# A change to a kernel

A Trainium2 kernel in raw Bass. Each change is traced through the code before it is run; then its result is given, and at the end why.

## The inputs

From the reference program:

~~~python
D_MODEL = 1024
BATCH = 1
SEQ = 256
DEPTH = 2
DEC_BATCH = 1
DEC_SEQ = 64
PAST_LEN = 128
CHUNK = 64
H_A = 4
DK_A = 128
DV_A = 128
CONV_W = 4
H_B = 4
DH_B = 64
BAND_CHUNKS = 8
REL_CLIP = 128
H_C = 4
DK_C = 64
DV_C = 64
ROPE_BASE = 10000.0
D_FF = 2816
EPS = 1e-6
NEG_INF = -1e30
MIX_A = H_A * DV_A
MIX_B = H_B * DH_B
MIX_C = H_C * DV_C
MIX = MIX_A + MIX_B + MIX_C
CONV_DIM = 2 * H_A * DK_A + H_A * DV_A
BAND = BAND_CHUNKS * CHUNK
IN_SIZES = (CONV_DIM, MIX_A, H_A, H_A, MIX_B, MIX_B, MIX_B, H_C * DK_C, H_C * DK_C, MIX_C, MIX_C)
IN_COLS = sum(IN_SIZES)
kernel_name = "hybrid_streaming_encoder_step"
_drawn_inputs = setup_inputs
def setup_inputs(seed: int = 0) -> dict:
    key = jax.random.key(seed)
    ks = jax.random.split(key, 32)
    f32 = jnp.float32
    nrm = lambda k, shape, scale: jax.random.normal(k, shape, f32) * scale
    band_len = min(BAND, PAST_LEN)
    dt = jnp.exp(jax.random.uniform(ks[20], (DEPTH, H_A), f32, math.log(1e-3), math.log(1e-1)))
    return {
        "x_prompt": nrm(ks[0], (BATCH, SEQ, D_MODEL), 1.0),
        "x_sample": nrm(ks[1], (DEC_BATCH, DEC_SEQ, D_MODEL), 1.0),
        "state_gdn": nrm(ks[2], (DEPTH, DEC_BATCH, H_A, DK_A, DV_A), DK_A ** -0.5),
        "state_conv": nrm(ks[3], (DEPTH, DEC_BATCH, CONV_W - 1, CONV_DIM), 1.0),
        "cache_band_k": nrm(ks[4], (DEPTH, DEC_BATCH, band_len, H_B, DH_B), 1.0),
        "cache_band_v": nrm(ks[5], (DEPTH, DEC_BATCH, band_len, H_B, DH_B), 1.0),
        "state_ret": nrm(ks[6], (DEPTH, DEC_BATCH, H_C, DK_C, DV_C), 0.5),
        "norm_ffn1": 1.0 + nrm(ks[7], (DEPTH, D_MODEL), 0.02),
        "w_ffn1_gate": nrm(ks[8], (DEPTH, D_MODEL, D_FF), D_MODEL ** -0.5),
        "w_ffn1_up": nrm(ks[9], (DEPTH, D_MODEL, D_FF), D_MODEL ** -0.5),
        "w_ffn1_down": nrm(ks[10], (DEPTH, D_FF, D_MODEL), D_FF ** -0.5),
        "norm_mix": 1.0 + nrm(ks[11], (DEPTH, D_MODEL), 0.02),
        "w_in": nrm(ks[12], (DEPTH, D_MODEL, IN_COLS), D_MODEL ** -0.5),
        "conv_w": nrm(ks[13], (DEPTH, CONV_W, CONV_DIM), CONV_W ** -0.5),
        "a_log": jnp.log(jax.random.uniform(ks[14], (DEPTH, H_A), f32, 1.0, 16.0)),
        "dt_bias": dt + jnp.log(-jnp.expm1(-dt)),
        "gdn_norm": 1.0 + nrm(ks[15], (DEPTH, DV_A), 0.02),
        "rel_bias": nrm(ks[16], (DEPTH, H_B, 2 * REL_CLIP + 1), 0.1),
        "w_out": nrm(ks[17], (DEPTH, MIX, D_MODEL), MIX ** -0.5),
        "norm_ffn2": 1.0 + nrm(ks[18], (DEPTH, D_MODEL), 0.02),
        "w_ffn2_gate": nrm(ks[19], (DEPTH, D_MODEL, D_FF), D_MODEL ** -0.5),
        "w_ffn2_up": nrm(ks[21], (DEPTH, D_MODEL, D_FF), D_MODEL ** -0.5),
        "w_ffn2_down": nrm(ks[22], (DEPTH, D_FF, D_MODEL), D_FF ** -0.5),
        "norm_final": 1.0 + nrm(ks[23], (D_MODEL,), 0.02),
    }
def setup_inputs(seed=0):
    import zlib
    import numpy as np
    out = dict(_drawn_inputs(seed))
    spreads = {}
    factors = {'norm_ffn1': 3.756,
     'gdn_norm': 22.617,
     'rel_bias': 23.104,
     'norm_ffn2': 5.332,
     'norm_final': 8.48,
     'cache_band_k': 3.996,
     'cache_band_v': 3.036}
    for name, (base, spread) in spreads.items():
        noise = np.random.default_rng([zlib.crc32(name.encode()), seed]).standard_normal(out[name].shape)
        drawn = base * np.exp(spread * noise) if base else spread * noise
        out[name] = jnp.asarray(drawn.astype(out[name].dtype))
    for name, factor in factors.items():
        out[name] = (out[name] * factor).astype(out[name].dtype)
    return out
~~~

## The kernel

This version passes the check below. Parts that the changes do not touch are left out, as marked.

~~~python
from contextlib import ExitStack
import math
import numpy as np
import concourse.bass as bass
from concourse import mybir
F32 = mybir.dt.float32
F32R = mybir.dt.float32r
ACT = mybir.ActivationFunctionType
ALU = mybir.AluOpType
AX_X = mybir.AxisListType.X
P = 128
DEPTH, D_MODEL, D_FF = 2, 1024, 2816
SEQ, DEC = 256, 64
T = SEQ + DEC
# ... lines 15 to 17 left out
KD = D_MODEL // P
KF = D_FF // P
NJ = KF // 2
H = 4
CONV_W, CONV_DIM = 4, 1536
CB = CONV_DIM // P
IN_COLS = 3848
TAIL0 = 2048
REL = 257
PAD = CONV_W - 1
# ... lines 28 to 33 stand in the diff
U_FFN = 2 * NJ + 2 * KD
U_FFN1, U_IN, U_OUT, U_FFN2 = 0, U_FFN, U_FFN + 16, U_FFN + 20
UNITS = 2 * U_FFN + 20
# ... lines 37 to 42 stand in the diff
            + [("kb", 0, 2312), ("qb", 0, 2056), ("vb", 0, 2568), ("z", 0, 1536), ("z", 1, 1792),
# ... lines 44 to 84 stand in the diff
    for s in STEPS:
        if s[0] == "Z":
# ... lines 87 to 103 stand in the diff
def constants():
    i = np.arange(P)
    f = np.float32
    parts = {}
# ... lines 108 to 114 left out
    rot = np.zeros((P, P), f)
# ... lines 116 to 122 left out
    half = 32
# ... lines 124 to 134 left out
    for L in (128, 64):
# ... lines 136 to 139 left out
    at, n = {}, 0
    for k, v in parts.items():
        at[k] = (n, v.shape[1])
        n += v.shape[1]
    return np.concatenate(list(parts.values()), 1), at
def build(nc, x_prompt, x_sample, state_gdn, state_conv, cache_k, cache_v, state_ret, norm_ffn1, w_g1, w_u1, w_d1,
          norm_mix, w_in, conv_w, a_log, dt_bias, gdn_norm, rel_bias, w_out, norm_ffn2, w_g2, w_u2, w_d2,
          norm_final, consts, y_prompt, y_sample, p_gdn, p_conv, p_k, p_v, p_ret, s_gdn, s_conv, s_k, s_v, s_ret):
    _, CAT = constants()
    ctx = ExitStack()
    with ctx:
        def sb(name, shape, dt=F32):
            return ctx.enter_context(nc.sbuf_tensor(name, shape, dt))
        def sem(name):
            return ctx.enter_context(nc.semaphore(name))
# ... lines 155 to 157 left out
        hh = sb("hh", [P, KD, T], F32R)
        hl = sb("hl", [P, KD, T], F32R)
        raw = sb("raw", [P, RAW, SLOT])
        whi = sb("whi", [P, SPLIT, SLOT], F32R)
        wlo = sb("wlo", [P, SPLIT, SLOT], F32R)
        tmp = sb("tmp", [P, 8, CW])
        rstd = sb("rstd", [P, T])
        parrow = sb("parrow", [NPAR, P])
        par = sb("par", [P, NPAR])
        bias = sb("bias", [P, H, 256])
        ck = sb("ck", [P, 256])
        cv = sb("cv", [P, 256])
# ... lines 170 to 174 left out
        with ExitStack() as ffn:
            act_hi = ffn.enter_context(nc.sbuf_tensor("act_hi", [P, KF, T], F32R))
            act_lo = ffn.enter_context(nc.sbuf_tensor("act_lo", [P, KF, T], F32R))
            gs = ffn.enter_context(nc.sbuf_tensor("gs", [P, 2, T], F32))
            prod = ffn.enter_context(nc.sbuf_tensor("prod", [P, 2, T], F32))
        with ExitStack() as ends:
            tok = ends.enter_context(nc.sbuf_tensor("tok", [P, 3, D_MODEL], F32))
        with ExitStack() as shared:
            up = shared.enter_context(nc.sbuf_tensor("up", [P, 4, UPW], F32))
# ... lines 184 to 186 left out
        qkv = sb("qkv", [P, CB, CW])
        bq = sb("bq", [P, 2, T])
        bk = sb("bk", [P, 2, T])
        bv = sb("bv", [P, 2, T])
# ... lines 191 to 215 stand in the diff
        mx = sb("mx", [P, 3, 3])
# ... lines 217 to 229 stand in the diff
            return cst[0:rows, at:at + (cols or n)]
        landed = [sem(f"landed{i}") for i in range(RAW)]
        hi_done = sem("hi_done")
        lo_done = sem("lo_done")
        unit_used = sem("unit_used")
# ... lines 235 to 240 left out
        bias_loaded = sem("bias_loaded")
        stored = sem("stored")
# ... lines 243 to 249 stand in the diff
        filled = [sem(f"filled{i}") for i in range(4)]
        drained = [sem(f"drained{i}") for i in range(4)]
        for n in ("y_normed", "y_turned", "y_out", "y_stored"):
            S[n] = sem(n)
        cleared = [*map(S.get, names), *filled, *drained]
# ... lines 255 to 257 left out
        def small(key):
            return psum[:, 4 + USE[key][0], :]
# ... lines 260 to 265 left out
        def wait_filled(eng, key):
            k, n = USE[key]
            eng.wait_ge(filled[k], n + 1)
        def wait_drained(eng, key):
            k, n = USE[key]
            eng.wait_ge(drained[k], n + 1)
        class Engine:
            def __init__(self, eng, step):
                self.eng, self.step, self.counts = eng, step, {}
            def do(self, ins, name=None):
                name = name or self.step
                self.counts[name] = self.counts.get(name, 0) + 1
                ins.then_inc(S[name], 1)
                self.eng.wait_ge(S[name], self.counts[name])
            def drain(self, ins, key):
                k, n = USE[key]
                ins.then_inc(drained[k], 1)
                self.eng.wait_ge(drained[k], n + 1)
            def do_at(self, ins, s, value):
                ins.then_inc(s, 1)
                self.eng.wait_ge(s, value)
        def in_turn(eng, first, blocks, last, body):
            for n in range(first):
                body(n, 0)
            assert (blocks - first - last) % 2 == 0
            with eng.Fori(0, (blocks - first - last) // 2) as i:
                body(first, i)
# ... lines 293 to 298 stand in the diff
            def load(layer, u, i, src):
                sp.wait_ge(lo_done, layer * UNITS + 4 * i + u + 1)
                n = src.shape[1] * src.shape[2]
                dst = raw[:, u % RAW, 0:n].rearrange("p (k c) -> p k c", k=src.shape[1])
                sp.dma_start(dst, src).then_inc(landed[u % RAW], 16)
# ... lines 304 to 325 left out
        def _(pool):
# ... lines 327 to 336 left out
            with pool.Fori(0, DEPTH) as layer:
# ... lines 338 to 381 left out
                def store(dst, src):
                    nonlocal stores
                    pool.dma_start(dst, src).then_inc(stored, 16)
                    stores += 16
                one = bass.ds(layer, 1)
                for step in STEPS:
# ... lines 388 to 402 stand in the diff
                            store(w[one].rearrange("a e (t p) h d -> p (a e t) (h d)", p=P), src[:, 0:2, :])
                        for w, src in ((s_k, btk), (s_v, btv)):
                            store(w[one].rearrange("a e p h d -> (a e p) (h d)"), src[0:DEC, 2, :])
# ... lines 406 to 429 left out
        def _(pe):
            def products(layer, u, i, nk, nb, hi, lo, banks, k0=0, start=True, stop=True, before=None):
                pe.wait_ge(lo_done, layer * UNITS + 4 * i + u + 1 + RAW)
                s, width = u % SPLIT, nb * P
                for b in range(nb):
                    out = psum[:, banks[b], 0:T]
                    for k in range(nk):
                        if before and b == 0:
                            before(k)
                        at = k * width + b * P
                        wh, wl = whi[:, s, at:at + P], wlo[:, s, at:at + P]
                        pe.matmul(out, wh, hi[:, k0 + k, :], start=start and k == 0, stop=False)
                        pe.matmul(out, wh, lo[:, k0 + k, :], start=False, stop=False)
                        mm = pe.matmul(out, wl, hi[:, k0 + k, :], start=False, stop=stop and k == nk - 1)
                mm.then_inc(unit_used, 1)
            def input_ready(norm):
                return lambda k: pe.wait_ge(S["hl_done"], norm * KD + k + 1)
# ... lines 447 to 488 left out
            for k in range(KD):
                for t, (c0, _, L) in enumerate(TILES):
                    mm = turn(psum[:, k, c0:c0 + L], tok[0:L, t, k * P:(k + 1) * P])
                mm.then_inc(x_turned, 1)
            pe.wait_ge(x_in, 2 * KD)
            for k in range(KD):
                pe.wait_ge(x_in, 2 * k + 2)
                mm = pe.matmul(psum[:, 4, 0:T], C("ones"), tmp[:, k, 0:T], start=k == 0, stop=k == KD - 1)
            mm.then_inc(x_turned, 1)
            with pe.Fori(0, DEPTH) as layer:
# ... lines 499 to 501 left out
                open_bank(pe, ("par",))
                fill(turn(small(("par",))[:, 0:NPAR], parrow[:, :]), ("par",))
# ... lines 504 to 523 stand in the diff
                    if kind in ("sA", "sB", "pT", "oB"):
                        b, r = t // 2, slice(64 * (t % 2), 64 * (t % 2) + 64)
                    if kind == "ba":
                        pe.wait_ge(S["unit_out"], 5)
                        for n, (c0, _, L) in enumerate(TILES):
                            mm = turn(bank[0:L, 8 * n:8 * n + 8], baT[:, c0:c0 + L])
                        fill(mm, step)
                    elif kind == "ss":
                        pe.wait_ge(S["sq2_done"], t + 1)
                        fill(pe.matmul(bank[:, 0:CW], C("ones"), tmp[:, t, :], start=True, stop=True), step)
                    elif kind == "dcol":
                        pe.wait_ge(S["gates_done"], 1)
                        for n, (_, _, L) in enumerate(TILES):
                            mm = pe.matmul(bank[0:L, H * n:H * n + H], C("utri", L, L), gt[0:L, G, n, :],
# ... lines 538 to 556 left out
                    elif kind == "kt":
                        for h in range(H):
                            mm = turn(bank[0:L, h * P:(h + 1) * P], k(h))
                        fill(mm, step)
                    elif kind == "T1":
                        pe.wait_ge(S["tri_done"], t + 1)
                        for h in range(H):
                            mm = turn(bank[0:L, h * L:(h + 1) * L], Vt[0:L, h, 0:L])
                        fill(mm, step)
                    elif kind == "Y":
                        s = step[2]
                        if s == LEVELS[t][0]:
# ... lines 569 to 574 stand in the diff
                        wait_drained(pe, ("Y", t, s))
                        open_bank(pe, ("Zt", t, s))
                        heads(("Zt", t, s), L, L, lambda h: Ysb[0:L, h, 0:L], lambda h: Vt[0:L, h, 0:L])
# ... lines 578 to 602 left out
                    elif kind == "btok":
                        pe.wait_ge(S["unit_out"], 10)
                        for b in range(2):
                            turn(bank[0:L, b * P:(b + 1) * P], bk[:, b, c0:c0 + L])
                            mm = turn(bank[0:L, 256 + b * P:256 + (b + 1) * P], bv[:, b, c0:c0 + L])
                        fill(mm, step)
                    elif kind == "bkc":
                        pe.wait_ge(cache_loaded, (layer + 1) * 32)
                        pe.wait_ge(state_loaded, (layer + 1) * 32)
                        for b in range(2):
# ... lines 613 to 619 stand in the diff
                        fill(pe.matmul(bank[:, P:3 * P], bq[r, b, P:2 * P], bk[r, b, 0:2 * P], start=True, stop=True), step)
                    elif kind == "sB":
                        wait_drained(pe, ("bkc",))
# ... lines 623 to 707 left out
        def _(act):
            A = act.activation
            def split_hi(layer, u, i=0, width=SLOT):
                act.wait_ge(landed[u % RAW], (layer * (UNITS // RAW) + i + u // RAW + 1) * 16)
                act.wait_ge(unit_used, layer * UNITS + 4 * i + u + 1)
                ins = A(whi[:, u % SPLIT, 0:width], raw[:, u % RAW, 0:width], ACT.Copy)
                ins.then_inc(hi_done, 1)
                act.wait_ge(hi_done, layer * UNITS + 4 * i + u + 1)
# ... lines 716 to 720 left out
            def ffn(layer, u0, f, norm, me):
# ... lines 722 to 732 left out
                def down(n, i):
# ... lines 734 to 738 left out
                    at = bass.ds(2 * i + n, 1)
                    me.do_at(A(tmp[:, at, 0:T], xT[:, at, :], ACT.Square), S["sq_done"], SQ0[f] + 2 * i + n + 1)
                in_turn(act, 1, NJ, 0, gate_up)
                in_turn(act, 2, KD, 2, down)
            def apply_norm(norm, hf, me):
                for k in range(KD):
# ... lines 745 to 750 stand in the diff
            act.wait_ge(first_load, 48)
            n = 0
            for k in range(KD):
                act.wait_ge(x_turned, k + 1)
                for dst, src, f in ((xT[:, k, :], psum[:, k, 0:T], ACT.Copy), (tmp[:, k, 0:T], xT[:, k, :], ACT.Square)):
# ... lines 756 to 761 stand in the diff
            A(rstd[:, :], rstd[:, :], ACT.Exp, scale=-0.5).then_inc(x_in, 1)
            act.wait_ge(x_in, n + 2)
            with act.Fori(0, DEPTH) as layer:
# ... lines 765 to 767 left out
                split_hi(layer, 0)
                apply_norm(0, 0, me)
# ... lines 770 to 815 stand in the diff
                        me.do(A(ea[:, :], ea[:, :], ACT.Exp))
                        me.do(A(gt[:, AX], gt[:, AX], ACT.Ln, bias=C("ones")[:, 0:1]), "gates_act")
                    elif kind == "ss":
# ... lines 819 to 821 left out
                        if t >= 2:
                            act.wait_ge(S["qk_normed"], t - 1)
                        me.drain(A(rn[:, t % 2, :], small(step)[:, 0:CW], ACT.Ln, bias=C("eps")), step)
                        if t < 4:
                            me.do(A(rn[:, t % 2, :], rn[:, t % 2, :], ACT.Exp, bias=C("qscale"), scale=-0.5), "rn_done")
                        else:
                            me.do(A(rn[:, t % 2, :], rn[:, t % 2, :], ACT.Exp, scale=-0.5), "rn_done")
                    elif kind == "dcol":
# ... lines 830 to 839 stand in the diff
                        wait_filled(act, step)
                        for h in range(H):
                            ins = A(kt[0:L, h, :], small(step)[0:L, h * P:(h + 1) * P], ACT.Copy, scale=lm[0:L, h, L - 1:L])
                            me.drain(ins, step) if h == H - 1 else me.do(ins)
                    elif kind == "T1":
                        wait_filled(act, step)
                        me.drain(A(Vn[0:L, :, 0:L], wide(small(step))[0:L], ACT.Copy), step)
# ... lines 847 to 878 left out
                    elif kind == "pT":
                        wait_filled(act, step)
                        me.do(A(pT[:, 0:448], small(step)[:, 0:448], ACT.Copy))
                        me.drain(A(pT[0:DEC, 448:512], small(step)[0:DEC, 448:512], ACT.Copy), step)
                    elif kind == "oB":
                        wait_filled(act, step)
                        r = slice(64 * (t % 2), 64 * (t % 2) + 64)
# ... lines 886 to 893 stand in the diff
                                   ACT.Copy), step)
                    elif kind == "cm":
# ... lines 896 to 900 left out
                for d in range(4):
                    split_hi(layer, U_OUT + d + 1)
                    act.wait_ge(S["x_updated"], SQ_OUT + d + 1)
                    at = slice(2 * d, 2 * d + 2)
# ... lines 905 to 915 left out
        def _(dve):
            V = dve
            def split_lo(layer, u, i=0, width=SLOT):
                dve.wait_ge(hi_done, layer * UNITS + 4 * i + u + 1)
                s = u % SPLIT
                V.tensor_tensor(wlo[:, s, 0:width], raw[:, u % RAW, 0:width], whi[:, s, 0:width].bitcast(F32),
                                ALU.subtract).then_inc(lo_done, 1)
                dve.wait_ge(lo_done, layer * UNITS + 4 * i + u + 1 + RAW)
# ... lines 924 to 927 left out
                me.do(V.tensor_tensor(hl[:, k, :], tmp[:, k, 0:T], hh[:, k, :].bitcast(F32), ALU.subtract), "hl_done")
# ... lines 929 to 962 left out
            with dve.Fori(0, DEPTH) as layer:
# ... lines 964 to 966 left out
                wait_filled(dve, ("par",))
                me.drain(V.tensor_copy(par[:, :], small(("par",))[:, 0:NPAR]), ("par",))
                apply_norm(R_F1, me)
# ... lines 970 to 1010 stand in the diff
                        me.drain(V.tensor_copy(bac[0:DEC, 2, :], bank[0:DEC, 16:24]), step)
                        dve.wait_ge(gate_loaded, (layer + 1) * 32)
# ... lines 1013 to 1016 left out
                        me.do(V.tensor_tensor(gt[:, AX], gt[:, AX], gt[:, GX], ALU.max), "gates_in")
                        dve.wait_ge(S["gates_act"], 1)
# ... lines 1019 to 1024 left out
                        me.do(V.tensor_tensor(qkv[:, t, :], qkv[:, t, :], rn[:, t % 2, :], ALU.mult), "qk_normed")
                    elif kind == "dcol":
# ... lines 1027 to 1029 left out
                        me.drain(V.tensor_scalar(gt[0:DEC, ND, 2], bank[0:DEC, 8:12], -1.0, None, ALU.mult), step)
                        dve.wait_ge(S["ed_done"], 1)
                        me.do(V.scalar_tensor_tensor(gt[:, NBE], gt[:, BETA], -1.0, gt[:, ED], ALU.mult, ALU.mult))
                    elif kind == "vt":
                        wait_filled(dve, step)
                        for h in range(H):
                            ins = V.tensor_scalar(vb[0:L, h, :], bank[0:L, h * P:(h + 1) * P], gt[0:L, BETA, t, h:h + 1],
# ... lines 1037 to 1043 stand in the diff
                                                         gt[0:L, ND, t, h:h + 1], C("future", L, L), ALU.add, ALU.add)
                            me.drain(ins, step) if h == H - 1 else me.do(ins)
                    elif kind == "G":
                        dve.wait_ge(S["lm_done"], t + 1)
                        wait_filled(dve, step)
                        me.drain(V.tensor_tensor(U[0:L, :, 0:L], wide(bank)[0:L], lm[0:L, :, 0:L], ALU.mult), step)
                        wait_filled(dve, ("Bb", t))
                        me.drain(V.tensor_tensor(U[0:L, :, 0:L], wide(small(("Bb", t)))[0:L], U[0:L, :, 0:L], ALU.mult),
                                 ("Bb", t))
                    elif kind == "QK":
                        wait_filled(dve, step)
                        me.drain(V.tensor_tensor(aT[0:L, :, 0:L], wide(bank)[0:L], lm[0:L, :, 0:L], ALU.mult), step)
                        if t:
                            q = qkv[:, 0:H, p0:p0 + L]
                            me.do(V.tensor_tensor(q, q, eD[:, :, 0:L], ALU.mult), "qs_done")
                        me.do(V.tensor_tensor(Vt[0:L, :, 0:L], U[0:L, :, 0:L], mask("level1"), ALU.mult))
                        me.do(V.tensor_tensor(Vt[0:L, :, 0:L], mask("ident"), Vt[0:L, :, 0:L], ALU.subtract))
# ... lines 1061 to 1066 stand in the diff
                        me.drain(V.tensor_tensor(Vt[0:L, :, 0:L], Vt[0:L, :, 0:L], wide(small(("Zt", t, s)))[0:L],
# ... lines 1068 to 1075 stand in the diff
                            ins = V.scalar_tensor_tensor(vb[0:L, h, :], bank[0:L, h * P:(h + 1) * P],
                                                         gt[0:L, NBE, t, h:h + 1], vb[0:L, h, :], ALU.mult, ALU.add)
                            me.drain(ins, step) if h == H - 1 else me.do(ins)
                    elif kind == "Su":
                        wait_filled(dve, step)
                        state = pS if t < 2 else sS
                        if t == 0:
# ... lines 1083 to 1089 stand in the diff
                        dve.wait_ge(S["gn_done"], NORMED.index(step) + 1)
                        dve.wait_ge(S["z_done"], 1)
                        dst = tmp[:, 0:H, c0:c0 + L]
# ... lines 1093 to 1095 left out
                    elif kind == "sA":
                        if t:
                            wait_filled(dve, ("pT", t - 1))
# ... lines 1099 to 1184 left out
def kernel(**inputs):
# ... lines 1186 to 1192 left out
    for name, a in arrays.items():
        args.append(nc.dram_tensor(name, a.shape, mybir.dt.from_np(a.dtype), kind="ExternalInput").ap())
    for i, shape in enumerate(_OUTS):
        args.append(nc.dram_tensor(f"out_{i}", shape, F32, kind="ExternalOutput").ap())
# ... lines 1197 to 1199 left out
~~~

## The check

Each version is built for the chip and then run in the instruction-level simulator with its race detector on. The run must end, and the outputs must be finite and agree with the reference within bounds. A version can fail by a data race, a semaphore race, a deadlock, NaN or inf, wrong values, a read of memory that it has not written, or a refusal by the build. The simulator fills memory that was never written with NaN and refuses most reads of bytes that still belong to an earlier tile.

## Change 1, to the kernel above

~~~diff
--- before.py
+++ after.py
@@ -28,6 +28,7 @@
 UPW = PAD + SEQ + PAD + DEC
 CW = UPW - PAD
 TILES = [(0, 0, 128), (128, 128, 128), (256, 256 + PAD, 64)]
+LN_EXP = "natural_log_exp_and_others"
 RAW, SPLIT = 4, 2
 SLOT = 2048
 DOWN_K = KF // 2
@@ -37,6 +38,7 @@
 assert UNITS % RAW == 0
 R_F1, R_MIX, R_F2, R_CONV, R_GDN, R_STATE, R_FINAL = 0, 8, 16, 24, 72, 73, 109
 NPAR = 117
+BUFFERS = ("vb", "kt", "aT", "Vt", "U", "Us", "Vn", "Ysb", "lm")
 PAR_LOADS = 7
 IN_UNITS = ([("conv", i, 256 * i) for i in range(4)] + [("tail", 0, TAIL0)]
             + [("conv", i, 256 * i) for i in (4, 5)]
@@ -44,41 +46,48 @@
                ("qc", 0, 2824), ("kc", 0, 3080), ("vc", 0, 3336), ("gc", 0, 3592)])
 CONV_UNIT = [0, 1, 2, 3, 5, 6]
 LEVELS = {t: [s for s in (2, 4, 8, 16, 32, 64) if s < L] for t, (_, _, L) in enumerate(TILES)}
+def weave(a, b):
+    out, done = [], 0
+    for i, x in enumerate(a):
+        out.append(x)
+        while done < len(b) and done * len(a) < (i + 1) * len(b):
+            out.append(b[done])
+            done += 1
+    return out + b[done:]
+def unit_steps(n, silu=()):
+    parts = [("part", n, i) for i in range(2 if IN_UNITS[n][0] == "tail" else 4)]
+    return [("hi", n + 1), *parts[:1], ("lo", n + 1), *parts[1:-1], *silu, *parts[-1:], ("out", n)]
 def mix_steps():
-    def tile_steps(t):
-        yield from (("vt", t), ("D", t), ("Bb", t), ("G", t), ("QK", t), ("kt", t), ("T1", t))
-        for s in LEVELS[t]:
-            yield ("Y", t, s)
-            yield ("Z", t, s)
-        if t:
-            yield ("kS", t)
-        yield from (("vn", t), ("o", t), ("Su", t), ("on", t))
-    chain = [s for t in range(3) for s in tile_steps(t)]
-    fill = [("unit", 8), ("unit", 9), ("btok", 0), ("btok", 1), ("btok", 2), ("bkc",), ("lc",)]
-    for h in range(H):
-        fill += [("sA", h), ("sB", h), ("pT", h), ("oB", h)]
-        if h % 2:
-            fill += [("unit", 10 + h // 2)]
-    fill += [("zs",), ("unit", 12), ("unit", 13), ("rot", 0), ("rot", 1), ("unit", 14), ("rot", 2), ("rot", 3),
-             ("unit", 15), ("gs",)]
-    for t in range(3):
-        fill += [("ctok", t), ("cqk", t), ("oC", t), ("R", t)]
-    fill += [("cm", 0), ("cv", 0), ("cm", 1), ("cv", 1)]
-    steps = [("unit", n) for n in range(7)] + [("ba",), ("unit", 7)] + [("ss", i) for i in range(8)] + [("dcol",)]
-    done = 0
-    for i, s in enumerate(chain):
-        if s[0] == "on" and ("zs",) not in steps:
-            while fill[done] != ("zs",):
-                steps.append(fill[done])
-                done += 1
-            steps.append(fill[done])
-            done += 1
-        steps.append(s)
-        while done < len(fill) and done * len(chain) < (i + 1) * len(fill):
-            steps.append(fill[done])
-            done += 1
-    return steps + fill[done:]
+    def levels(t):
+        return [[("Y", t, s), ("Z", t, s)] for s in LEVELS[t]]
+    def units(*ns):
+        return [s for n in ns for s in unit_steps(n)]
+    steps, pairs = [], 0
+    for n in range(7):
+        conv = n in CONV_UNIT
+        steps += unit_steps(n, [("silu", pairs - 1)] if pairs and conv else [])
+        if conv:
+            steps += [("conv", pairs)]
+            pairs += 1
+    steps += weave([("silu", pairs - 1), ("ba",)] + [("ss", i) for i in range(4)] + [("dcol",), ("vt", 0), ("vt", 1)]
+                   + [("ss", i) for i in range(4, 8)], units(7, 8, 9))
+    chain = [(kind, t) for kind in ("D", "Bb", "G", "QK", "kt", "T1") for t in range(2)]
+    for a, b in zip(levels(0), levels(1)):
+        chain += [a[0], b[0], a[1], b[1]]
+    heads = [(kind, h) for h in range(H) for kind in ("sA", "sB", "pT", "oB")]
+    steps += weave(chain, [("btok", 0), ("btok", 1), ("btok", 2), ("bkc",)] + weave(heads, units(10, 11))
+                   + [("lc",), ("zs",)])
+    state_chain = [(kind, t) for t in range(2) for kind in ("kS", "vn", "o", "Su", "on") if (kind, t) != ("kS", 0)]
+    inverse = [(kind, 2) for kind in ("vt", "D", "Bb", "G", "QK", "kt", "T1")] + [s for pair in levels(2) for s in pair]
+    retention = [(kind, t) for t in range(3) for kind in ("ctok", "cqk", "oC", "R")]
+    steps += weave(weave(inverse, state_chain) + [(kind, 2) for kind in ("kS", "vn", "o", "Su", "on")],
+                   units(12) + [("rot", 0), ("rot", 1)] + units(13) + [("rot", 2), ("rot", 3)] + units(14)
+                   + weave(retention, units(15) + [("gs",)]) + [("cm", 0), ("cv", 0), ("cm", 1), ("cv", 1)])
+    return steps
 STEPS = mix_steps()
+NO_BANK = ("hi", "lo", "part", "out", "conv", "silu", "zs", "gs")
+PER_TILE = ("vt", "D", "Bb", "G", "QK", "kt", "T1", "Y", "Z", "kS", "vn", "o", "Su", "on", "btok", "ctok", "cqk", "oC",
+            "R")
 def small_uses():
     yield ("par",)
     yield ("stat", 0)
@@ -87,17 +96,14 @@
             yield ("Zt",) + s[1:]
             if s[2] != LEVELS[s[1]][-1]:
                 yield s
-        elif s[0] not in ("unit", "zs", "gs"):
+        elif s[0] not in NO_BANK:
             yield s
     yield ("stat", 1)
     yield ("stat", 2)
 NORMED = [s for s in STEPS if s[0] in ("on", "cv")]
-LEVEL_DONE = {}
-for _t in range(3):
-    for _s in LEVELS[_t][:-1]:
-        LEVEL_DONE[_t, _s] = len(LEVEL_DONE) + 1
+LEVEL_DONE = {s[1:]: i + 1 for i, s in enumerate(s for s in STEPS if s[0] == "Z" and s[2] != LEVELS[s[1]][-1])}
 assert STEPS.index(("bkc",)) < min(STEPS.index(("kS", 2)), STEPS.index(("oC", 2)))
-assert STEPS.index(("oB", H - 1)) < STEPS.index(("unit", 12))
+assert STEPS.index(("oB", H - 1)) < STEPS.index(("out", 12))
 SQ0, SQ_OUT = (0, 12), 8
 STORES = 10
 USE = {key: (i % 4, i // 4) for i, key in enumerate(small_uses())}
@@ -191,25 +197,25 @@
         gc = sb("gc", [P, 2, T])
         lastc = sb("lastc", [P, 2, PAD, CB])
         lastr = parrow[0:2 * PAD * CB, :]
-        baT = sb("baT", [8, T])
         bac = sb("bac", [P, 3, 8])
         gt = sb("gt", [P, 8, 3, H])
         GX, AX, RX, G, BETA, ND, ED, NBE = range(8)
-        ug = sb("ug", [P, H, P])
-        bi = sb("bi", [P, H, P])
         rn = sb("rn", [P, 2, CW])
-        vb = sb("vb", [P, H, P])
-        kt = sb("kt", [P, H, P])
-        lm = sb("lm", [P, H, P])
-        eD = sb("eD", [P, H, P])
-        edl = sb("edl", [P, H])
-        aT = sb("aT", [P, H, P])
-        U = sb("U", [P, H, P])
-        Us = sb("Us", [P, H, P])
-        Vt = sb("Vt", [P, H, P])
-        Vn = sb("Vn", [P, H, P])
-        Ysb = sb("Ysb", [P, H, P])
-        vn = sb("vn", [P, H, P])
+        edl = sb("edl", [P, 3, H])
+        def square(buf, at=0, n=P):
+            return buf.rearrange("p h l -> p (h l)")[:, at:at + H * n].rearrange("p (h l) -> p h l", h=H)
+        B = []
+        for t in range(2):
+            names = "vb kt aT Vt U Us Vn" + (" Ysb lm" if t else "")
+            B.append({n: sb(f"{n}{t}", [P, H, P])[:, :, :] for n in names.split()})
+        B[0]["lm"], B[0]["Ysb"] = square(tmp[:, 0:4, :]), square(tmp[:, 0:4, :], H * P)
+        half = H * DEC
+        B.append(dict(U=square(B[1]["U"], 0, DEC), Us=square(B[1]["U"], half, DEC), Vn=square(B[1]["Us"], 0, DEC),
+                      Ysb=square(B[1]["Us"], half, DEC), lm=square(B[1]["lm"], 0, DEC),
+                      aT=square(B[1]["lm"], half, DEC), vb=B[1]["Vn"], kt=B[1]["Ysb"], Vt=square(rn[:, :, :], 0, DEC)))
+        eD = square(tmp[:, 6:8, :])
+        vn = B[0]["U"]
+        osq, rno = (B[0][n].rearrange("p h l -> p (h l)") for n in ("Us", "Vn"))
         pS = sb("pS", [P, H, P])
         pR = sb("pR", [P, 2, 64])
         prob = sb("prob", [P, 2 * T])
@@ -217,13 +223,12 @@
         pT = sb("pT", [P, 512])
         btk = sb("btk", [P, 3, 256])
         btv = sb("btv", [P, 3, 256])
-        kcT = sb("kcT", [P, 2, P])
+        kcT = ck[:, :].rearrange("p (b t) -> p b t", b=2)
         ctk, ctv = ck, cv
         aC = pT[:, :].rearrange("p (h l) -> p h l", h=H)
         oC = prob[:, :].rearrange("p (b l) -> p b l", b=2)
-        osq = sb("osq", [P, 512])
         rsc = sb("rsc", [P, T])
-        rno = sb("rno", [P, 512])
+        baT = rsc[0:8, :]
         psum = ctx.enter_context(nc.psum_tensor("psum", [P, 8, 512], F32))
         def C(name, rows=P, cols=None):
             at, n = CAT[name]
@@ -243,7 +248,7 @@
         layer_open = sem("layer_open")
         arrived = sem("arrived")
         names = ("gate_silu product act_hi_done act_lo_done x_updated sq_done rstd_done hf_done hh_done hl_done "
-                 "unit_out conv_done silu_done sq2_done rn_done qk_normed gates_in gates_act gates_done spread ed_done "
+                 "unit_out conv_even conv_odd silu_done sq2_done rn_done qk_normed gates_in gates_act gates_done spread ed_done "
                  "eD_done lm_done tri_done level_done qs_done z_done gc_done gn_done gated maxima exps probs "
                  "rope_done upper_half qd_done oc_sq bias_masked opening act_step dve_step pool_step").split()
         S = {n: sem(n) for n in names}
@@ -293,6 +298,19 @@
                 body(first + 1, i)
             for n in range(blocks - last, blocks):
                 body(n, 0)
+        def convolve(eng, me, i, c, done):
+            b, src = 2 * i + c, up[:, 2 * (i % 2) + c, :]
+            state = par[:, R_STATE:R_STATE + PAD * CB].rearrange("p (r b) -> p b r", r=PAD)
+            me.do(eng.tensor_copy(src[:, PAD + SEQ:PAD + SEQ + PAD], state[:, b, :]))
+            for s, end in enumerate((PAD + SEQ, UPW)):
+                me.do(eng.tensor_copy(lastc[:, s, :, b], src[:, end - PAD:end]))
+            for j in range(CONV_W):
+                w = par[:, R_CONV + j * CB + b:R_CONV + j * CB + b + 1]
+                if j == 0:
+                    me.do(eng.tensor_scalar(qkv[:, b, :], src[:, 0:CW], w, None, ALU.mult))
+                else:
+                    me.do(eng.scalar_tensor_tensor(qkv[:, b, :], src[:, j:j + CW], w, qkv[:, b, :], ALU.mult, ALU.add),
+                          done if j == CONV_W - 1 else None)
         block = ctx.enter_context(nc.Block())
         @block.sync
         def _(sp):
@@ -388,15 +406,22 @@
                     if step[0] == "D":
                         t = step[1]
                         L = TILES[t][2]
-                        if t == 0:
-                            pool.wait_ge(S["gates_done"], 1)
-                        else:
-                            wait_drained(pool, ("Bb", t - 1))
+                        ug, bi = B[t]["Us"], B[t]["Vn"]
+                        pool.wait_ge(S["gates_done"], 1)
+                        if t == 2:
+                            wait_drained(pool, ("Zt", 1, LEVELS[1][-1]))
                         for h in range(H):
                             me.do(pool.tensor_scalar(ug[0:L, h, 0:L], C("utri", L, L), gt[0:L, G, t, h:h + 1], None,
                                                      ALU.mult))
                             me.do(pool.tensor_scalar(bi[0:L, h, 0:L], C("ident", L, L), gt[0:L, BETA, t, h:h + 1],
                                                      None, ALU.mult), "spread" if h == H - 1 else None)
+                    elif step[0] == "conv":
+                        i = step[1]
+                        pool.wait_ge(S["unit_out"], CONV_UNIT[i] + 1)
+                        if i == 0:
+                            me.do(pool.memset(up[:, 1, 0:PAD], 0.0))
+                            me.do(pool.memset(up[:, 3, 0:PAD], 0.0))
+                        convolve(pool, me, i, 1, "conv_odd")
                     elif step == ("btok", 2):
                         wait_drained(pool, step)
                         for w, src in ((p_k, btk), (p_v, btv)):
@@ -504,20 +529,34 @@
                 ffn_products(layer, U_FFN1, 0, 0)
                 for step in STEPS:
                     kind, t = step[0], (step[1] if len(step) > 1 else None)
-                    if kind == "unit":
-                        if t >= 2:
-                            pe.wait_ge(S["unit_out"], t - 1)
+                    if kind == "part":
+                        part, s = step[2], (U_IN + t) % SPLIT
+                        if part == 0:
+                            pe.wait_ge(lo_done, layer * UNITS + U_IN + t + 1 + RAW)
+                            if t >= 2:
+                                pe.wait_ge(S["unit_out"], t - 1)
                         nb = 1 if IN_UNITS[t][0] == "tail" else 2
-                        products(layer, U_IN + t, 0, KD, nb, hh, hl, (2 * (t % 2), 2 * (t % 2) + 1),
-                                 before=None if t else input_ready(1))
-                        continue
-                    if kind in ("zs", "gs"):
+                        b, k0 = part // 2, part % 2 * (KD // 2)
+                        out = psum[:, 2 * (t % 2) + b, 0:T]
+                        for k in range(k0, k0 + KD // 2):
+                            if t == 0 and b == 0:
+                                pe.wait_ge(S["hl_done"], KD + k + 1)
+                            at = (k * nb + b) * P
+                            wh, wl = whi[:, s, at:at + P], wlo[:, s, at:at + P]
+                            pe.matmul(out, wh, hh[:, k, :], start=k == 0, stop=False)
+                            pe.matmul(out, wh, hl[:, k, :], start=False, stop=False)
+                            mm = pe.matmul(out, wl, hh[:, k, :], start=False, stop=k == KD - 1)
+                        if part == 2 * nb - 1:
+                            mm.then_inc(unit_used, 1)
+                    if kind in NO_BANK:
                         continue
                     if kind != "Z":
                         open_bank(pe, step)
                         bank = small(step)
-                    if kind not in ("ba", "ss", "dcol", "bkc", "lc", "sA", "sB", "pT", "oB", "rot", "cm", "cv"):
+                    if kind in PER_TILE:
                         c0, p0, L = TILES[t]
+                        vb, kt, aT, Vt, U, Us, Vn, Ysb, lm = map(B[t].get, BUFFERS)
+                        ug, bi = Us, Vn
                         q = lambda h: qkv[:, h, p0:p0 + L]
                         k = lambda h: qkv[:, H + h, p0:p0 + L]
                         state, rstate = (pS, pR) if t < 2 else (sS, sR)
@@ -569,6 +608,8 @@
                             wait_drained(pe, ("T1", t))
                         else:
                             pe.wait_ge(S["level_done"], LEVEL_DONE[t, s // 2])
+                            wait_drained(pe, ("Zt", t, s // 2))
+                            wait_drained(pe, ("Z", t, s // 2))
                         heads(step, L, L, lambda h: Us[0:L, h, 0:L], lambda h: Vn[0:L, h, 0:L])
                     elif kind == "Z":
                         s = step[2]
@@ -613,7 +654,8 @@
                             mm = turn(bank[:, b * P:(b + 1) * P], ck[:, b * P:(b + 1) * P])
                         fill(mm, step)
                     elif kind == "lc":
-                        pe.wait_ge(S["conv_done"], 6)
+                        pe.wait_ge(S["conv_even"], 6)
+                        pe.wait_ge(S["conv_odd"], 6)
                         fill(turn(bank[0:2 * PAD * CB, 0:P], lastc[:, :, :, :].rearrange("p s r b -> p (s r b)")), step)
                     elif kind == "sA":
                         pe.matmul(bank[:, 0:P], bq[r, b, 0:P], bk[r, b, 0:P], start=True, stop=True)
@@ -745,6 +787,7 @@
                     act.wait_ge(S["hf_done"], hf * KD + k + 1)
                     me.do(A(hh[:, k, :], tmp[:, k, 0:T], ACT.Copy), "hh_done")
             def statistics(i, me):
+                act.preload_act_table_set(LN_EXP)
                 key = ("stat", i)
                 wait_filled(act, key)
                 rsqrt(rstd[:, :], small(key)[:, 0:T], 1.0 / D_MODEL, me, key, "rstd_done")
@@ -756,6 +799,7 @@
                     A(dst, src, f).then_inc(x_in, 1)
                     n += 1
                     act.wait_ge(x_in, n)
+            act.preload_act_table_set(LN_EXP)
             act.wait_ge(x_turned, KD + 1)
             A(rstd[:, :], psum[:, 4, 0:T], ACT.Ln, bias=C("eps"), scale=1.0 / D_MODEL).then_inc(x_in, 1)
             act.wait_ge(x_in, n + 1)
@@ -770,46 +814,42 @@
                 ffn(layer, U_FFN1, 0, 0, me)
                 statistics(0, me)
                 apply_norm(1, 1, me)
-                silu_pairs = 0
-                def conv_silu():
-                    nonlocal silu_pairs
-                    act.wait_ge(S["conv_done"], silu_pairs + 1)
-                    pair = qkv[:, 2 * silu_pairs:2 * silu_pairs + 2, :]
-                    me.do(A(pair, pair, ACT.Silu), "silu_done")
-                    silu_pairs += 1
                 for step in STEPS:
                     kind, t = step[0], (step[1] if len(step) > 1 else None)
-                    if kind not in ("unit", "zs", "gs", "ba", "ss", "dcol", "bkc", "lc", "sA", "sB", "pT", "oB", "rot",
-                                    "cm", "cv"):
+                    if kind in PER_TILE:
                         c0, p0, L = TILES[t]
+                        vb, kt, aT, Vt, U, Us, Vn, Ysb, lm = map(B[t].get, BUFFERS)
                         wide = lambda x: x[:, 0:H * L].rearrange("p (h l) -> p h l", h=H)
-                    if kind == "unit":
-                        if t < 15:
-                            split_hi(layer, U_IN + t + 1, 0, KD * P if IN_UNITS[t + 1][0] == "tail" else SLOT)
-                        else:
-                            split_hi(layer, U_OUT)
-                        if t < 7 and t - 1 in CONV_UNIT:
-                            conv_silu()
+                    if kind == "hi":
+                        tail = t < len(IN_UNITS) and IN_UNITS[t][0] == "tail"
+                        split_hi(layer, U_IN + t, 0, KD * P if tail else SLOT)
+                    elif kind == "silu":
+                        act.wait_ge(S["conv_even"], t + 1)
+                        act.wait_ge(S["conv_odd"], t + 1)
+                        me.do(A(qkv[:, 2 * t:2 * t + 2, :], qkv[:, 2 * t:2 * t + 2, :], ACT.Silu), "silu_done")
+                    elif kind == "out":
                         wait_products(layer, U_IN + t)
                         what, i, _ = IN_UNITS[t]
                         src = psum[:, 2 * (t % 2):2 * (t % 2) + 2, 0:T]
                         if what == "conv":
                             slot = 2 * (i % 2)
                             if i >= 2:
-                                act.wait_ge(S["conv_done"], i - 1)
+                                act.wait_ge(S["conv_even"], i - 1)
+                                act.wait_ge(S["conv_odd"], i - 1)
                             me.do(A(up[:, slot:slot + 2, PAD:PAD + SEQ], src[:, :, 0:SEQ], ACT.Copy))
                             me.do(A(up[:, slot:slot + 2, PAD + SEQ + PAD:UPW], src[:, :, SEQ:T], ACT.Copy), "unit_out")
                         elif what == "tail":
                             me.do(A(baT[:, :], src[0:8, 0, :], ACT.Copy), "unit_out")
                         else:
                             if what == "z":
-                                act.wait_ge(S["conv_done"], 6)
+                                act.wait_ge(S["conv_even"], 6)
+                                act.wait_ge(S["conv_odd"], 6)
                                 dst = z[:, 2 * i:2 * i + 2, :]
                             else:
                                 dst = dict(qb=bq, kb=bk, vb=bv, qc=bq, kc=bk, vc=bv, gc=gc)[what][:, :, :]
                             me.do(A(dst, src, ACT.Copy), "unit_out")
                     elif kind == "ba":
-                        conv_silu()
+                        act.preload_act_table_set(LN_EXP)
                         act.wait_ge(S["gates_in"], 1)
                         me.do(A(gt[:, AX], gt[:, AX], ACT.Exp, scale=-1.0))
                         me.do(A(gt[:, BETA], bac[:, :, 0:H], ACT.Exp, scale=-1.0))
@@ -830,10 +870,12 @@
                         wait_drained(act, step)
                         me.do(A(gt[:, ED], gt[:, ND], ACT.Exp, scale=-1.0), "ed_done")
                     elif kind == "D":
+                        wait_filled(act, step)
                         if t:
-                            wait_drained(act, ("Su", t - 1))
-                        wait_filled(act, step)
-                        me.do(A(eD[:, :, 0:L], wide(small(step)), ACT.Exp), "eD_done")
+                            if t == 2:
+                                act.wait_ge(S["qs_done"], 1)
+                            me.do(A(edl[:, t, :], wide(small(step))[:, :, L - 1], ACT.Exp))
+                            me.do(A(eD[:, :, 0:L], wide(small(step)), ACT.Exp), "eD_done")
                         wait_drained(act, step)
                         me.do(A(lm[0:L, :, 0:L], lm[0:L, :, 0:L], ACT.Exp), "lm_done")
                     elif kind == "kt":
@@ -886,8 +928,10 @@
                         me.drain(A(tmp[r, 4 + t // 2, 0:T], small(step)[r, 0:T], ACT.Copy), step)
                     elif kind == "zs":
                         me.do(A(z[:, :, :], z[:, :, :], ACT.Silu), "z_done")
+                        act.preload_act_table_set(LN_EXP)
                     elif kind == "gs":
                         me.do(A(gc[:, :, :], gc[:, :, :], ACT.Silu), "gc_done")
+                        act.preload_act_table_set(LN_EXP)
                     elif kind == "oC":
                         wait_filled(act, step)
                         me.drain(A(oC[:, :, c0:c0 + L], small(step)[:, 0:256].rearrange("p (b l) -> p b l", b=2)[:, :, 0:L],
@@ -970,41 +1014,25 @@
                 ffn(layer, U_FFN1, 0, me)
                 dve.wait_ge(S["rstd_done"], 1)
                 apply_norm(R_MIX, me)
-                me.do(V.memset(up[:, :, 0:PAD], 0.0))
+                me.do(V.memset(up[:, 0, 0:PAD], 0.0))
+                me.do(V.memset(up[:, 2, 0:PAD], 0.0))
                 me.do(V.memset(bac[:, :, :], 0.0))
                 me.do(V.memset(gt[:, ND], 0.0))
                 me.do(V.memset(mx[:, :, :], 1.0))
                 for step in STEPS:
                     kind, t = step[0], (step[1] if len(step) > 1 else None)
                     bank = small(step) if step in USE else None
-                    if kind not in ("unit", "zs", "gs", "ba", "ss", "dcol", "bkc", "lc", "sA", "sB", "pT", "oB", "rot",
-                                    "cm", "cv"):
+                    if kind in PER_TILE:
                         c0, p0, L = TILES[t]
+                        vb, kt, aT, Vt, U, Us, Vn, Ysb, lm = map(B[t].get, BUFFERS)
                         wide = lambda x: x[:, 0:H * L].rearrange("p (h l) -> p h l", h=H)
                         mask = lambda name: C(name, L, L)[:, None, :].to_broadcast([L, H, L])
-                    if kind == "unit":
-                        if t < 15:
-                            split_lo(layer, U_IN + t + 1, 0, KD * P if IN_UNITS[t + 1][0] == "tail" else SLOT)
-                        else:
-                            split_lo(layer, U_OUT)
-                        what, i, _ = IN_UNITS[t]
-                        if what == "conv":
-                            dve.wait_ge(S["unit_out"], t + 1)
-                            slot = 2 * (i % 2)
-                            state = par[:, R_STATE:R_STATE + PAD * CB].rearrange("p (r b) -> p b r", r=PAD)
-                            me.do(V.tensor_copy(up[:, slot:slot + 2, PAD + SEQ:PAD + SEQ + PAD],
-                                                state[:, 2 * i:2 * i + 2, :]))
-                            for s, end in enumerate((PAD + SEQ, UPW)):
-                                me.do(V.tensor_copy(lastc[:, s, :, 2 * i:2 * i + 2].rearrange("p r b -> p b r"),
-                                                    up[:, slot:slot + 2, end - PAD:end]))
-                            for c in range(2):
-                                b = 2 * i + c
-                                w = lambda j: par[:, R_CONV + j * CB + b:R_CONV + j * CB + b + 1]
-                                me.do(V.tensor_scalar(qkv[:, b, :], up[:, slot + c, 0:CW], w(0), None, ALU.mult))
-                                for j in range(1, CONV_W):
-                                    me.do(V.scalar_tensor_tensor(qkv[:, b, :], up[:, slot + c, j:j + CW], w(j),
-                                                                 qkv[:, b, :], ALU.mult, ALU.add),
-                                          "conv_done" if c and j == CONV_W - 1 else None)
+                    if kind == "lo":
+                        tail = t < len(IN_UNITS) and IN_UNITS[t][0] == "tail"
+                        split_lo(layer, U_IN + t, 0, KD * P if tail else SLOT)
+                    elif kind == "conv":
+                        dve.wait_ge(S["unit_out"], CONV_UNIT[t] + 1)
+                        convolve(dve, me, t, 0, "conv_even")
                     elif kind == "ba":
                         wait_filled(dve, step)
                         me.do(V.tensor_copy(bac[:, 0:2, :].rearrange("p t c -> p (t c)"), bank[:, 0:16]))
@@ -1037,7 +1065,10 @@
                                                   None, ALU.mult)
                             me.drain(ins, step) if h == H - 1 else me.do(ins)
                     elif kind == "D":
-                        dve.wait_ge(S["eD_done"], t + 1)
+                        if t:
+                            dve.wait_ge(S["eD_done"], t)
+                        if t == 2:
+                            wait_drained(dve, ("kt", 1))
                         wait_filled(dve, step)
                         for h in range(H):
                             ins = V.scalar_tensor_tensor(lm[0:L, h, 0:L], bank[0:L, h * L:(h + 1) * L],
@@ -1061,6 +1092,10 @@
                         me.do(V.tensor_tensor(Us[0:L, :, 0:L], U[0:L, :, 0:L], mask("level2"), ALU.mult), "tri_done")
                     elif kind == "Z":
                         s = step[2]
+                        if s != LEVELS[t][-1]:
+                            wait_filled(dve, ("Y", t, s))
+                            me.do(V.tensor_tensor(Us[0:L, :, 0:L], U[0:L, :, 0:L], mask(f"level{2 * s}"), ALU.mult),
+                                  "level_done")
                         wait_filled(dve, ("Zt", t, s))
                         if s != LEVELS[t][-1]:
                             wait_filled(dve, step)
@@ -1068,8 +1103,6 @@
                                                  ALU.subtract), ("Zt", t, s))
                         if s != LEVELS[t][-1]:
                             me.drain(V.tensor_tensor(Vn[0:L, :, 0:L], Vn[0:L, :, 0:L], wide(bank)[0:L], ALU.subtract), step)
-                            me.do(V.tensor_tensor(Us[0:L, :, 0:L], U[0:L, :, 0:L], mask(f"level{2 * s}"), ALU.mult),
-                                  "level_done")
                     elif kind == "kS":
                         wait_filled(dve, step)
                         for h in range(H):
@@ -1083,7 +1116,7 @@
                             me.drain(V.tensor_copy(state[:, :, :].rearrange("p h v -> p (h v)"), bank[:, :]), step)
                         else:
                             for h in range(H):
-                                ins = V.scalar_tensor_tensor(state[:, h, :], state[:, h, :], eD[:, h, L - 1:L],
+                                ins = V.scalar_tensor_tensor(state[:, h, :], state[:, h, :], edl[:, t, h:h + 1],
                                                              bank[:, h * P:(h + 1) * P], ALU.mult, ALU.add)
                                 me.drain(ins, step) if h == H - 1 else me.do(ins)
                     elif kind == "on":
~~~

### Trace

1. Hunks in order.
- Constants: `LN_EXP`, `BUFFERS`.
- `mix_steps`: `weave` and `unit_steps` replace ("unit", n) by hi/part/lo/out steps. Tiles 0 and 1 are interleaved, and `conv` and `silu` become steps.
- `small_uses` filters by `NO_BANK`, so `USE` (four PSUM banks, 4 to 7) is renumbered. `LEVEL_DONE` follows the Z order of STEPS.
- SBUF: per-tile dictionaries `B`. lm0 and Ysb0 alias tmp[0:4], eD aliases tmp[6:8], tile 2 aliases tile 1 and rn, vn aliases U0, osq/rno alias Us0/Vn0, kcT aliases ck, baT aliases rsc. `edl` becomes [P, 3, H].
- Semaphores: `conv_done` splits into `conv_even` and `conv_odd`.
- `convolve` is shared by VectorE and GpSimd; Pool gains a conv branch and new waits in D.
- TensorE: `part` matmuls; extra waits in Y; lc waits on both conv semaphores.
- ScalarE: table preloads, hi/silu/out branches, D writes edl.
- VectorE: lo/conv branches, waits in D, `level_done` moved ahead in Z, Su reads edl.

2. Space. Removed: thirteen [P, H, P] buffers at 2048 bytes = 26624, osq and rno 4096, kcT 1024, baT 1280, together 33024. Added: 7 + 9 buffers at 2048 = 32768, and edl grows from 16 to 48 bytes. The net is 224 bytes less. Space is not the failure.

3. Unit splitting. For n = 0 the steps are hi 1, part 0, lo 1, parts 1 to 3, out 0. `at = (k * nb + b) * P` equals the old `k * width + b * P`. The tail unit has nb = 1 and two parts, and part 1 meets `part == 2 * nb - 1`, so `unit_used` still rises once per unit. For n = 15, hi 16 addresses U_IN + 16 = U_OUT with the full SLOT. Part 0 waits `lo_done` at `layer * UNITS + U_IN + t + 1 + RAW`, the formula in `products`. The split's hand-off still matches.

4. Convolution. Could ScalarE overwrite an `up` slot that one engine still reads? Slot pair 2*(i%2) is rewritten at i ≥ 2 after `conv_even` and `conv_odd` both reach i - 1, and each engine increments its own once per pair at `j == CONV_W - 1`. Pool waits `unit_out` ≥ CONV_UNIT[i] + 1 before touching up. silu t waits t + 1 on both; lc waits 6 on both. All counts are reachable.

5. Aliases of tmp. Does eD in tmp[6:8] meet the squares of ss 6 and 7? TensorE reads them before D, and MATMULs complete in program order as the TensorE page of the Trainium skill states. ScalarE writes eD after `wait_filled(act, ("D", 1))`, so those reads are over. For t = 2, `act.wait_ge(S["qs_done"], 1)` holds the write until QK 1 has read eD. The rot lines are left out, so any scratch they use in tmp cannot be checked.

6. edl and eD_done. ScalarE skips tile 0, so `eD_done` is 1 after D 1 and 2 after D 2; VectorE waits `eD_done` ≥ t. edl is completed before eD by `me.do`, so Su's read of edl[:, t] is covered.

7. Tile 2 aliases. vb2 is Vn1: VectorE writes it after vt 2 is filled, which follows Y(1, 64) on TensorE. Pool writes ug2 (inside U1) and bi2 (inside Us1) after `wait_drained(pool, ("Zt", 1, LEVELS[1][-1]))`, and VectorE's last mask read of U1 and TensorE's last read of Us1 precede that drain. lm2 waits for kt 1 drained. These close.

8. Bank rotation. `USE` gives the key at position i bank i % 4 and use i // 4. Every key must be drained before the key four places on opens. A drain that sits in a later step is therefore a question: VectorE drains Bb only in the G branch, in this order:
`dve.wait_ge(S["lm_done"], t + 1)`, `wait_filled(dve, step)`, `me.drain(... U ..., step)`, `wait_filled(dve, ("Bb", t))`, `me.drain(..., ("Bb", t))`.
So Bb's bank is freed only after G has been filled. How many keys lie from Bb to G?

9. The second large weave, counted. `chain` has 6 kinds × 2 tiles = 12, then LEVELS[0] and LEVELS[1] hold 2, 4, 8, 16, 32, 64, six each, and each zip adds four entries: 24. Length 36. The second list: btok 0, 1, 2 and bkc are 4; `weave(heads, units(10, 11))` has 16 + 2 × 7 = 30; lc and zs are 2. Length 36. In `weave` the test is `done * 36 < (i + 1) * 36`, so exactly one filler follows each chain entry.

10. The first trips, with D 0 at position m:
- D 0: m; btok 0: m+1
- D 1: m+2; btok 1: m+3
- Bb 0: m+4; btok 2: m+5
- Bb 1: m+6; bkc: m+7
- G 0: m+8

None of btok, bkc, D, Bb or G is in `NO_BANK`, so each takes a position. Bb 0 and G 0 are exactly four apart: same bank k, with use n for Bb 0 and n + 1 for G 0. Bb 1 (m+6) and G 1 (m+10, after sA 0 at m+9) coincide as well.

11. Running it. TensorE fills Bb 0, btok 2, Bb 1 and bkc, then at G 0 calls `open_bank(pe, step)`. Its body is left out; `wait_drained` and the use number show the protocol, in which use n + 1 of a bank may open once `drained[k]` reaches n + 1, the value that Bb 0's drain produces. VectorE, after its earlier drains, reaches G 0 and stands at `wait_filled(dve, ("G", 0))`, `filled[k]` ≥ n + 2, before draining Bb 0. TensorE waits for VectorE's drain and VectorE waits for TensorE's fill. Can another engine drain Bb 0? The printed G branch does it, and a second drain elsewhere would put the bank's count off by one. In the old order Bb and G were adjacent in a tile's chain with only sparse filler between, so the gap stayed below four.

12. Could the cycle be escaped by timing? No: both engines take their instructions in order and the positions are fixed at build time, in the first trip of the layer loop. ScalarE's wait on `lm` comes from D, which completes. Nothing releases bank k.

13. Remaining places. In Z the moved `level_done` write of Us follows `wait_filled(dve, ("Y", t, s))`, so TensorE's read of Us is over, and the next Y waits for `level_done` and both drains. kcT over ck is written only after bkc's transposes read ck.

14. Weighing. The aliases and semaphores traced in the printed lines close; rot's scratch stays unseen. The Bb 0 / G 0 bank coincidence is certain on every schedule and is met in the first layer, before any output. The residual doubt is the unprinted body of `open_bank`. The forecast is that the run stops with TensorE waiting on `drained` and VectorE on `filled`.

Verdict before the run: it deadlocks (chance of passing: 4 in 100).

### Result

The version was refused by the build.

~~~text
ValueError: I-685: Engine Pool is invalid for TensorScalarPtr instruction. Must be DVE. A scalar_tensor_tensor runs only on the Vector engine (DVE), and the compiler refuses the program. Use nc.vector.scalar_tensor_tensor
  line 1230, in kernel: build(nc, *args)
  line 343, in build: @block.gpsimd
  line 424, in _: convolve(pool, me, i, 1, "conv_odd")
  line 312, in convolve: me.do(eng.scalar_tensor_tensor(qkv[:, b, :], src[:, j:j + CW], w, qkv[:, b, :], ALU.mult, ALU.add),
~~~

## Trying a fix

The message refuses `scalar_tensor_tensor` on Pool: it runs only on DVE. Lines 343 and 424 lead through `@block.gpsimd` to `convolve(pool, me, i, 1, "conv_odd")`, and line 312 issues the instruction for j = 1 to 3. The change set this off by sharing VectorE's `convolve` with Pool. Moving the odd block back would undo the split, so Pool needs a multiply into scratch and an add. `tmp[:, 7, :]` serves: `unit_out` ≥ 1 follows all `hl_done`, and ScalarE's silu 5 waits for `conv_odd` 6 before `gates_act` releases VectorE. No other printed Pool line uses the instruction. Trace steps 9 to 11 hold a second fault behind it, the Bb/G bank cycle; draining Bb before waiting for G mends that too.

~~~diff
--- before.py
+++ after.py
@@ -309,4 +309,8 @@
                 if j == 0:
                     me.do(eng.tensor_scalar(qkv[:, b, :], src[:, 0:CW], w, None, ALU.mult))
+                elif c:
+                    me.do(eng.tensor_scalar(tmp[:, 7, :], src[:, j:j + CW], w, None, ALU.mult))
+                    me.do(eng.tensor_tensor(qkv[:, b, :], tmp[:, 7, :], qkv[:, b, :], ALU.add),
+                          done if j == CONV_W - 1 else None)
                 else:
                     me.do(eng.scalar_tensor_tensor(qkv[:, b, :], src[:, j:j + CW], w, qkv[:, b, :], ALU.mult, ALU.add),
@@ -1077,9 +1081,9 @@
                     elif kind == "G":
                         dve.wait_ge(S["lm_done"], t + 1)
-                        wait_filled(dve, step)
-                        me.drain(V.tensor_tensor(U[0:L, :, 0:L], wide(bank)[0:L], lm[0:L, :, 0:L], ALU.mult), step)
                         wait_filled(dve, ("Bb", t))
-                        me.drain(V.tensor_tensor(U[0:L, :, 0:L], wide(small(("Bb", t)))[0:L], U[0:L, :, 0:L], ALU.mult),
+                        me.drain(V.tensor_tensor(U[0:L, :, 0:L], wide(small(("Bb", t)))[0:L], lm[0:L, :, 0:L], ALU.mult),
                                  ("Bb", t))
+                        wait_filled(dve, step)
+                        me.drain(V.tensor_tensor(U[0:L, :, 0:L], wide(bank)[0:L], U[0:L, :, 0:L], ALU.mult), step)
                     elif kind == "QK":
                         wait_filled(dve, step)
~~~

Pool now issues only tensor_scalar and tensor_tensor, each completed through `me.do`, and `conv_odd` still rises once per pair. No space is added. VectorE frees Bb's bank before it waits for G, and the product is the same but for rounding. The risks are an unprinted use of tmp during the convolutions, another late drain in the woven order such as sA against sB, and the many new aliases, none of which has been run. Chance of passing: 58 in 100.

The patched version passed the check.

The run confirms that the build accepts the patched `convolve` and that no deadlock or race appears; the patched version was not run on a chip. Pool does not issue only `tensor_scalar` and `tensor_tensor`, as the text before the run says: its convolution branch also issues `tensor_copy` and `memset`, and the build accepts these too. It cures the refusal and keeps the split. The odd block gives up the fused form, with seven arithmetic instructions per block where it had four. That no left-out line needs `tmp[:, 7, :]` meanwhile was assumed. No run tested the G hunk alone, so the deadlock stays unproven.

## Why change 1 failed

The deciding rule is one of engine legality, and it comes from the build's message: `scalar_tensor_tensor` runs on the Vector engine alone. For j = 0 the helper calls `eng.tensor_scalar`, which Pool already used in its D branch and which the message leaves alone.

Before the change the same call was `V.scalar_tensor_tensor` inside the VectorE program, so both blocks of a pair had it on a legal engine.

On a chip. The build refuses this version, so no program exists and nothing reaches a chip.

The trace in hindsight. Step 4 went wrong. It treated `convolve` only as a matter of slots and counts, "each engine increments its own once per pair at `j == CONV_W - 1`", and did not ask whether every instruction in the shared helper is legal on both engines. The printed `eng.scalar_tensor_tensor` beside `convolve(pool, me, i, 1, "conv_odd")`, where VectorE alone had issued it before, was the place to ask. The refusal's wording was not printed before the run, but the move to another engine was.

Steps 8 to 12 argue for a second fault, and their count of positions holds. The patched version leaves `chain` as it was, so Bb 0 and G 0 still share a bank, but VectorE now drains Bb before it waits for G. The deadlock is likely but was never run, since the build refused the only version that had it. Step 14 ranked it first although a build refusal comes before any execution. Its words "before any output" do not hold either: Pool's stores of `p_k` and `p_v` wait for the drain of ("btok", 2), which comes before G 0 in `STEPS`.

To carry over. When a helper that issued its instructions on VectorE is parameterised by engine and also called on GpSimd, check each instruction in it for legality on the new engine before tracing its semaphores and slots; a build refusal precedes any deadlock.
